# A change to a kernel

A Trainium2 kernel in Tile for eight cores. Each change is traced through the code before it is run; then its result is given, and at the end why.

## The inputs

From the reference program:

~~~python
D_MODEL = 1024
BATCH = 1
SEQ = 2048
DEPTH = 1
DELTA_HEAD_DIM = 128
DELTA_WIDTH = D_MODEL // 2
N_DELTA_HEADS = DELTA_WIDTH // DELTA_HEAD_DIM
SHORT_CONV = 5
CHUNK = 64
POOL_WINDOWS = (2, 4, 8, 16)
N_POOL_GROUPS = len(POOL_WINDOWS)
POOL_WIDTH = D_MODEL - DELTA_WIDTH
POOL_GROUP_DIM = POOL_WIDTH // N_POOL_GROUPS
MIX_WIDTH = DELTA_WIDTH + POOL_WIDTH
IN_COLS = 4 * DELTA_WIDTH + 4 * N_DELTA_HEADS + POOL_WIDTH
N_EXPERTS = 16
EC_CAPACITY = 2
EXPERT_FF = 2 * D_MODEL
RMS_EPS = 1e-6
kernel_name = 'hybrid_deltanet_pool_ecmoe_encoder'
_drawn_inputs = setup_float32
def setup_float32(seed: int = 0) -> dict:
    key = jax.random.key(0)
    ks = jax.random.split(key, 20)
    H = N_DELTA_HEADS
    nrm = lambda k, shape, fan_in: jax.random.normal(k, shape, jnp.float32) * (fan_in ** -0.5)
    gain = lambda k, shape: 1.0 + 0.02 * jax.random.normal(k, shape, jnp.float32)
    def dt_bias(k):
        dt = jnp.exp(jax.random.uniform(k, (DEPTH, H), jnp.float32, math.log(1e-3), math.log(1e-1)))
        return dt + jnp.log(-jnp.expm1(-dt))
    return {
        'x': jax.random.normal(ks[0], (BATCH, SEQ, D_MODEL), jnp.float32),
        'norm_mix_w': gain(ks[1], (DEPTH, D_MODEL)),
        'w_in': nrm(ks[2], (DEPTH, D_MODEL, IN_COLS), D_MODEL),
        'conv_w': nrm(ks[3], (DEPTH, SHORT_CONV, 3 * DELTA_WIDTH), SHORT_CONV),
        'a_log_fwd': jnp.log(jax.random.uniform(ks[4], (DEPTH, H), jnp.float32, 1.0, 16.0)),
        'dt_bias_fwd': dt_bias(ks[5]),
        'a_log_bwd': jnp.log(jax.random.uniform(ks[6], (DEPTH, H), jnp.float32, 1.0, 16.0)),
        'dt_bias_bwd': dt_bias(ks[7]),
        'head_norm_w': gain(ks[8], (DEPTH, DELTA_HEAD_DIM)),
        'pool_w': nrm(ks[9], (DEPTH, N_POOL_GROUPS, POOL_GROUP_DIM, POOL_GROUP_DIM), POOL_GROUP_DIM),
        'pool_scale': gain(ks[10], (DEPTH, POOL_WIDTH)),
        'w_out': nrm(ks[11], (DEPTH, MIX_WIDTH, D_MODEL), MIX_WIDTH),
        'norm_ffn_w': gain(ks[12], (DEPTH, D_MODEL)),
        'router_w': nrm(ks[13], (DEPTH, D_MODEL, N_EXPERTS), D_MODEL),
        'expert_w_gate': nrm(ks[14], (DEPTH, N_EXPERTS, D_MODEL, EXPERT_FF), D_MODEL),
        'expert_w_up': nrm(ks[15], (DEPTH, N_EXPERTS, D_MODEL, EXPERT_FF), D_MODEL),
        'expert_w_down': nrm(ks[16], (DEPTH, N_EXPERTS, EXPERT_FF, D_MODEL), EXPERT_FF),
        'norm_final_w': gain(ks[17], (D_MODEL,)),
    }
def setup_float32(seed=0):
    import zlib
    import numpy as np
    out = dict(_drawn_inputs(seed))
    spreads = {}
    factors = {'norm_mix_w': 3.033,
     'a_log_fwd': 3.184,
     'head_norm_w': 5.873,
     'pool_scale': 4.106,
     'norm_ffn_w': 4.433,
     'norm_final_w': 2.876}
    for name, (base, spread) in spreads.items():
        noise = np.random.default_rng([zlib.crc32(name.encode()), seed]).standard_normal(out[name].shape)
        drawn = base * np.exp(spread * noise) if base else spread * noise
        out[name] = __import__('jax').numpy.asarray(drawn.astype(out[name].dtype))
    for name, factor in factors.items():
        out[name] = (out[name] * factor).astype(out[name].dtype)
    return out
def setup_inputs():
    return {k: jnp.asarray(v).astype(jnp.bfloat16) for k, v in setup_float32(0).items()}
~~~

## The kernel

This version passes the check below. Parts that the changes do not touch are left out, as marked.

~~~python
import numpy as np
from concourse import mybir, bass
BF = mybir.dt.bfloat16
F32 = mybir.dt.float32
H16 = mybir.dt.float16
U32 = mybir.dt.uint32
ALU = mybir.AluOpType
ACT = mybir.ActivationFunctionType
AX = mybir.AxisListType
C8 = ("core_a", "core_b", "hbm")
GROUPS = [list(range(8))]
EPS = 1e-6
OFFSET = 7
NSET = 3
NWA, NWB = 2, 7
def input_shard_spec():
    w = (None, C8, None, None)
    return {"expert_w_gate": w, "expert_w_up": w, "expert_w_down": w}
def _consts():
    i = np.arange(128)
    row, col = i[:, None], i[None, :]
    lev = np.zeros((128, 7, 128), np.float32)
    for n, s in enumerate([1, 2, 4, 8, 16, 32, 64]):
        lev[:, n, :] = ((row // (2 * s)) == (col // (2 * s))) & ((row // s) % 2 == 1) & ((col // s) % 2 == 0)
    halo = np.ones((8, 16, 1), np.float32)
    halo[0, :8] = 0
    halo[7, 8:] = 0
    pw = np.zeros((3, 272, 4, 256), np.float32)
    for v, blk in enumerate((0, 1, 7)):
        for g, w in enumerate((2, 4, 8, 16)):
            lo, hi = w // 2, w - w // 2 - 1
            for j in range(256):
                t = 256 * blk + j
                a, b = max(t - lo, 0), min(t + hi + 1, 2048)
                pw[v, a - 256 * blk + 8:b - 256 * blk + 8, g, j] = 1.0 / (b - a)
                pw[v, j + 8, g, j] -= 1.0
    pw = pw.reshape(3, 272, 1024)
    pos = np.zeros((128, 16, 2), np.float32)
    for c in range(16):
        pos[:, c, 0] = 2 * i + c % 2
        pos[:, c, 1] = c // 2
    rev = np.eye(128)[::-1]
    ij = np.concatenate([np.eye(128), rev], 1)
    misc = np.zeros((128, 256 + 128 + 32 + 896), np.float32)
    misc[:, 0:256] = np.arange(256)[None]
    misc[:, 256:384] = (row < col)
    misc[:, 384:416] = pos.reshape(128, 32)
    misc[:, 416:1312] = lev.reshape(128, 896)
    f = np.zeros((128, 4, 128), np.float32)
    f[:, 0] = rev
    f[:, 1] = row <= col
    f[:, 2] = np.where(col >= row, 1e30, 0.0)
    sgn = np.tile(np.repeat([1.0, -1.0, 1.0, -1.0], 4)[None], (128, 1))
    f[:, 3, 0:16] = sgn
    return dict(ij=ij.astype(np.float16), cf=f.reshape(128, 512).astype(np.float32), halo=halo, pw=pw.astype(np.float16), misc=misc.astype(np.float16))
def kernel(tc, ins, outs):
    nc = tc.nc
    V, S, G, PE = nc.vector, nc.scalar, nc.gpsimd, nc.tensor
    cst = _consts()
    ij_d = nc.inline_tensor(cst["ij"], name="identrev")
    cf_d = nc.inline_tensor(cst["cf"], name="cfmask")
    halo_d = nc.inline_tensor(cst["halo"], name="haloflag")
    pw_d = nc.inline_tensor(cst["pw"], name="poolwin")
    misc_d = nc.inline_tensor(cst["misc"], name="miscc")
    hall_d = nc.dram_tensor("hall", [2048, 1024], H16)
    acc_d = [nc.dram_tensor(f"acc{e}", [2048, 1024], BF) for e in range(2)]
    pid = nc.partition_id()
    dirv = pid // 4
    with tc.sbuf_pool(name="sb", bufs=1) as sb, tc.psum_pool(name="ps", bufs=1) as ps:
        pool_st = tc.sbuf_pool(name="pst", bufs=1, side="right", reuse_waits="tile")
        sst = pool_st.__enter__()
        pool_u = tc.sbuf_pool(name="pu", bufs=1, reuse_waits="tile")
        su = pool_u.__enter__()
        pool_ab = tc.sbuf_pool(name="pab", bufs=1, reuse_waits="tile")
        sab = pool_ab.__enter__()
        pool_a1 = tc.sbuf_pool(name="pa1", bufs=1, reuse_waits="tile")
        sa1 = pool_a1.__enter__()
        Bz, Zz = [], []
        for lst, nm in ((Bz, "Bz"), (Zz, "Zz")):
            for j in range(NSET):
                lst.append(sst.tile([128, 6, 4, 128], H16, name=f"{nm}{j}"))
        S.preload_act_table_set("natural_log_exp_and_others")
        mh = sb.tile([128, 8], F32, name="mh")
        V.memset(mh[:], -0.5)
        epst = sb.tile([128, 1], F32, name="epst")
        V.memset(epst[:], EPS)
        def rsq(ap):
            G.tensor_tensor(out=ap, in0=ap, in1=mh[0:ap.shape[0], 0:ap.shape[1]], op=ALU.pow)
        def rsq_act(ap, n):
            S.activation(out=ap, in_=ap, func=ACT.Ln, scale=1.0 / n, bias=epst[0:ap.shape[0], :])
            S.activation(out=ap, in_=ap, func=ACT.Exp, scale=-0.5)
        def big(shape=(128, 512), dt=F32):
            return ps.tile(list(shape), dt, name="big", tag="big", bufs=5)
        x = ins["x"][0]
        xt = sb.tile([128, 2, 1024], BF, name="xt")
        xv = x[bass.ds(pid * 256, 256), :].rearrange("(i p) d -> p i d", p=128)
        xh = sa1.tile([16, 1024], BF, name="xh")
        ij = sb.tile([128, 256], H16, name="ij")
        ident, rev = ij[:, 0:128], ij[:, 128:256]
        vec = sb.tile([68, 128], BF, name="vec")
        hflag = sb.tile([16, 1], F32, name="hflag")
        nc.sync.dma_start(out=xt[:, 0, :], in_=xv[:, 0, :])
        nc.scalar.dma_start(out=ij[:], in_=ij_d[:, :])
        nc.sync.dma_start(out=xh[0:8, :], in_=x[bass.ds((pid * 256 + 2040) % 2048, 8), :])
        nc.sync.dma_start(out=xh[8:16, :], in_=x[bass.ds((pid * 256 + 256) % 2048, 8), :])
        nc.scalar.dma_start(out=vec[60:68, :], in_=ins["norm_mix_w"].rearrange("o (c p) -> (o c) p", p=128))
        nc.sync.dma_start(out=xt[:, 1, :], in_=xv[:, 1, :])
        nc.scalar.dma_start(out=vec[0:60, :], in_=ins["conv_w"][0].rearrange("s (c p) -> (s c) p", p=128))
        nc.scalar.dma_start(out=hflag[:], in_=halo_d[bass.ds(pid, 1), :, :].rearrange("o p f -> (o p) f"))
        alog = sa1.tile([128, 8], BF, name="alog")
        dtb = sa1.tile([128, 2, 2, 4], BF, name="dtb")
# ... lines 112 to 115 left out
        win = [(su if j >= 4 else sa1 if j < 3 else sab).tile([128, 8, n], BF, name=f"win{j}") for j, n in enumerate((512, 16, 512, 512, 512, 512))]
        wi = ins["w_in"][0].rearrange("(k p) c -> p k c", p=128)
        cols = (512, 2048, 0, 1024, 1536, 2064)
        for j, a in enumerate(cols):
            nc.sync.dma_start(out=win[j][:], in_=wi[:, :, a:a + win[j].shape[2]])
        wk, wab, wq, wv, wz, wu = win
        cf = sb.tile([128, 4, 128], F32, name="cf")
        G.dma_start(out=cf[:].rearrange("p a b -> p (a b)"), in_=cf_d[:, :])
        revf, trif = cf[:, 0, :], cf[:, 1, :]
        for j in range(NSET):
            for t in (Bz[j], Zz[j]):
                G.memset(t[:].rearrange("p l c s -> p (l c s)"), 0.0)
        misc = sb.tile([128, 1312], H16, name="misc")
        G.dma_start(out=misc[:], in_=misc_d[:, :])
        iota, tris, pos = misc[:, 0:256], misc[:, 256:384], misc[:, 384:416]
        lev = misc[:, 416:1312].rearrange("p (l s) -> p l s", l=7)
        vec2 = sb.tile([13, 128], BF, name="vec2")
        G.dma_start(out=vec2[0:8, :], in_=ins["norm_ffn_w"].rearrange("o (c p) -> (o c) p", p=128))
        G.dma_start(out=vec2[8:9, :], in_=ins["head_norm_w"][:, :])
        G.dma_start(out=vec2[9:13, :], in_=ins["pool_scale"].rearrange("o (c p) -> (o c) p", p=128))
        rwt = sb.tile([128, 8, 16], BF, name="rwt")
        poolw = sb.tile([128, 4, 128], BF, name="poolw")
        pwin = su.tile([128, 3, 1024], H16, name="pwin")
        nc.sync.dma_start(out=poolw[:], in_=ins["pool_w"][0].rearrange("g c d -> c g d"))
        edge = (pid + 6) // 7 + pid // 7
        nc.sync.dma_start(out=pwin[:, 0:2, :], in_=pw_d[bass.ds(edge, 1), 0:256, :].rearrange("o (a p) f -> p (o a) f", p=128))
        nc.sync.dma_start(out=pwin[0:16, 2, :], in_=pw_d[bass.ds(edge, 1), 256:272, :].rearrange("o p f -> p (o f)"))
        nc.sync.dma_start(out=rwt[:], in_=ins["router_w"][0].rearrange("(k p) e -> p k e", p=128))
        ones_b = sb.tile([128, 128], H16, name="ones_b")
        V.memset(ones_b[:], 1.0)
        ones_f = sb.tile([128, 128], F32, name="ones_f")
        V.memset(ones_f[:], 1.0)
        ident_b = sb.tile([128, 128], BF, name="ident_b")
        def keep_warm(n):
            warm = big((128, 128))
            for j in range(n):
                PE.matmul(warm[:], lhsT=ones_b[:], rhs=ones_b[:], start=True, stop=True)
        E_ = mybir.EngineType
        man0 = tc.manual_schedule(engines={E_.PE, E_.Activation, E_.DVE})
        man0.__enter__()
        keep_warm(32)
        vecT = sb.tile([128, 68], F32, name="vecT")
        wmix = vecT[:, 60:68]
        diag = sab.tile([128, 60, 128], H16, name="diag")
        def diags(wch):
            for h in range(4):
                for s in range(5):
                    j = 12 * s + 4 * wch + h
                    V.tensor_scalar(out=diag[:, j, :], in0=ident, scalar1=vecT[:, j:j + 1], scalar2=None, op0=ALU.mult)
        junk = sb.tile([128, 1024], BF, name="junk")
        junk2 = sa1.tile([128, 1024], BF, name="junk2")
        ss = sa1.tile([128, 4], F32, name="ss")
        V.memset(ss[:], 1.0)
        xn = sa1.tile([128, 2, 1024], H16, name="xn")
        xnh = sa1.tile([16, 1024], H16, name="xnh")
        xT = su.tile([128, 8, 272], H16, name="xT")
        S.activation(out=junk[:], in_=xt[:, 0, :], func=ACT.Square, accum_out=ss[:, 0:1])
        rsq_act(ss[:, 0:1], 1024)
        V.scalar_tensor_tensor(out=junk2[:], in0=xt[:, 1, :], scalar=1.0, in1=xt[:, 1, :], op0=ALU.mult, op1=ALU.mult, accum_out=ss[:, 1:2])
# ... lines 175 to 179 left out
        S.activation(out=junk[0:16, :], in_=xh[:], func=ACT.Square, accum_out=ss[0:16, 2:3])
        rsq_act(ss[0:16, 2:3], 1024)
        xps = [big((128, 8, 128), H16) for i in range(3)]
        def norm_x(i):
            V.tensor_scalar(out=xn[:, i, :], in0=xt[:, i, :], scalar1=ss[:, i:i + 1], scalar2=None, op0=ALU.mult)
            for k in range(8):
                PE.transpose(xps[i][:, k, :], xn[:, i, 128 * k:128 * k + 128], ident)
        def scale_x(i):
            V.tensor_tensor(out=xT[:, :, 8 + 128 * i:136 + 128 * i], in0=xps[i][:], in1=wmix.unsqueeze(2).broadcast_to([128, 8, 128]), op=ALU.mult)
        norm_x(0)
        norm_x(1)
        V.tensor_tensor(out=ss[0:16, 2:3], in0=ss[0:16, 2:3], in1=hflag[:], op=ALU.mult)
# ... lines 192 to 198 left out
        V.tensor_tensor(out=xT[:, :, 0:8], in0=p[:, :, 0:8], in1=wmix.unsqueeze(2).broadcast_to([128, 8, 8]), op=ALU.mult)
        V.tensor_tensor(out=xT[:, :, 264:272], in0=p[:, :, 8:16], in1=wmix.unsqueeze(2).broadcast_to([128, 8, 8]), op=ALU.mult)
        keep_warm(6)
        Mg = sab.tile([128, 8, 2, 2], F32, name="Mg")
        nea = sa1.tile([128, 8], F32, name="nea")
        sp = sa1.tile([128, 3, 2, 16], F32, name="sp")
        gb = sa1.tile([128, 2, 2, 2, 4], F32, name="gb")
# ... lines 206 to 223 left out
        def gate_beta_rev():
            p = big((128, 2, 2, 4))
            PE.matmul(p[:], lhsT=revf, rhs=gb[:, :, 1], start=True, stop=True)
            for i in range(2):
                V.tensor_copy(Mg[:, 4:8, 1 - i].rearrange("p h w -> p w h"), p[:, i])
        Mk = sab.tile([128, 8, 2, 256], H16, name="Mk")
        Mq = sab.tile([128, 8, 2, 256], H16, name="Mq")
        pr = sab.tile([128, 12, 260], H16, name="pr")
        ssq = sab.tile([128, 2, 2, 4], F32, name="ssq")
        def proj(wch, w, hs):
            for h in hs:
                ct = 4 * wch + h
                p = big((128, 260))
                for k in range(8):
                    PE.matmul(p[:], lhsT=w[:, k, 128 * h:128 * h + 128], rhs=xT[:, k, 6:266], start=(k == 0), stop=(k == 7))
                if h % 2:
                    S.copy(pr[:, ct, :], p[:])
                else:
                    V.tensor_copy(pr[:, ct, :], p[:])
        def conv(wch, i, out):
            p = big()
            for h in range(4):
                ct = 4 * wch + h
                for s in range(5):
                    PE.matmul(p[:, 128 * h:128 * h + 128], lhsT=pr[:, ct, 128 * i + s:128 * i + s + 128], rhs=diag[:, 12 * s + ct, :], start=(s == 0), stop=(s == 4))
            S.activation(out=out, in_=p[:].rearrange("p (h d) -> p h d", h=4), func=ACT.Silu)
        def reverse(Mx, i, eng):
            p = big((128, 4, 128))
            PE.matmul(p[:], lhsT=rev, rhs=Mx[:, 0:4, i, 128:256], start=True, stop=True)
            if eng is S:
                S.copy(Mx[:, 4:8, 1 - i, 128:256], p[:])
            else:
                V.tensor_copy(Mx[:, 4:8, 1 - i, 128:256], p[:])
        sls = {}
        def conv_norm(wch):
            q = 1 if wch == 0 else 0
            for i in range(2):
                t = sab.tile([128, 4, 128], H16, name="sl", bufs=4)
                conv(wch, i, t[:])
                sls[wch, i] = t
                for h in range(4):
                    V.scalar_tensor_tensor(out=junk[:, 128 * h:128 * h + 128], in0=t[:, h, :], scalar=1.0, in1=t[:, h, :], op0=ALU.mult, op1=ALU.mult, accum_out=ssq[:, q, i, h:h + 1])
            sv = ssq[:, q].rearrange("p i h -> p (i h)")
            V.tensor_scalar(out=sv, in0=sv, scalar1=EPS, scalar2=None, op0=ALU.add)
            rsq(sv)
        def scale_t(wch, Mx):
            q = 1 if wch == 0 else 0
            for i in range(2):
                if q:
                    qn = sab.tile([128, 4, 128], H16, name="qn", bufs=2)
# ... lines 274 to 287 left out
        zs = sb.tile([128, 2, 512], H16, name="zs")
        def zproj(i):
            p = big()
            for k in range(8):
                PE.matmul(p[:], lhsT=xT[:, k, 8 + 128 * i:136 + 128 * i], rhs=wz[:, k, :], start=(k == 0), stop=(k == 7))
            zt_ = su.tile([128, 512], F32, name="zt_", bufs=1)
            S.activation(out=zt_[:], in_=p[:], func=ACT.Tanh, scale=0.5)
            V.scalar_tensor_tensor(out=zs[:, i, :], in0=zt_[:], scalar=1.0, in1=p[:], op0=ALU.add, op1=ALU.mult)
# ... lines 296 to 309 left out
        stk = sst.tile([128, 8, 512], H16, name="stk")
        stq = sst.tile([128, 8, 512], H16, name="stq")
        stg = sst.tile([128, 8, 4], F32, name="stg")
        def send(pairs):
            with tc.collective(replica_groups=GROUPS, shared_outs=[d[:] for d, _ in pairs], sems=len(pairs)) as cc:
                for (dst, src), sem in zip(pairs, cc.sems):
                    n = cc.remote_dma_broadcast_einops(dst[:], src[:].rearrange("p s i w -> p s (i w)"), remote_sem=sem, rearrange="R p S f -> S p R f")
                for (dst, src), sem in zip(pairs, cc.sems):
                    cc.wait_inc(sem, n, acquire=[dst[:]])
        send([(stg, Mg), (stk, Mk)])
        conv_norm(0)
# ... lines 321 to 327 left out
        G16 = sb.tile([128, 16, 2], F32, name="G16")
# ... lines 329 to 331 left out
        maskb = sb.tile([128, 128], BF, name="maskb")
# ... lines 333 to 336 left out
        gg = sb.tile([128, 3, 16], F32, name="gg")
        V.tensor_copy(gg[:, 0, :], pg[:, 0, :])
        V.tensor_copy(gg[:, 2, :], pg[:, 1, :])
        V.tensor_tensor(out=gg[:, 1, :], in0=gg[:, 2, :], in1=gg[:, 0, :], op=ALU.subtract)
        eg = sb.tile([128, 3, 16], F32, name="eg")
        S.activation(out=eg[:], in_=gg[:], func=ACT.Exp)
        eg16 = sb.tile([128, 16], H16, name="eg16")
        V.tensor_copy(eg16[:], eg[:, 0, :])
        bw = sb.tile([128, 2, 16], F32, name="bw")
        V.tensor_scalar(out=bw[:, 1, :], in0=G16[:, :, 1], scalar1=-1.0, scalar2=None, op0=ALU.mult)
        V.tensor_tensor(out=bw[:, 0, :], in0=bw[:, 1, :], in1=eg[:, 0, :], op=ALU.mult)
# ... lines 348 to 350 left out
        def rows(gi):
            prow = big((128, 4, 128))
            for c in range(4):
                n = 4 * gi + c
                PE.matmul(prow[:, c, :], lhsT=G16[:, n, 0:1].broadcast_to([128, 128]), rhs=trif, start=True, stop=False)
                PE.matmul(prow[:, c, :], lhsT=ident_b[:], rhs=maskb[:], start=False, stop=True)
            E = sb.tile([128, 4, 128], H16, name="E", bufs=3)
            for c in range(4):
                n = 4 * gi + c
                S.activation(out=E[:, c, :], in_=prow[:, c, :], func=ACT.Exp, scale=-1.0, bias=gg[:, 0, n:n + 1])
            return E
# ... lines 362 to 364 left out
        vecT2 = sb.tile([128, 13], F32, name="vecT2")
        V.tensor_copy(vecT2[:], v2ps[:, 0:13])
        wffn = vecT2[:, 0:8]
        whead = sb.tile([128, 1], F32, name="whead")
        V.tensor_scalar(out=whead[:], in0=vecT2[:, 8:9], scalar1=0.5, scalar2=None, op0=ALU.mult)
        wpool = vecT2[:, 9:13]
        ocT = sb.tile([128, 8, 256], H16, name="ocT")
        ut = su.tile([128, 3, 512], H16, name="ut")
        pd = su.tile([128, 4, 256], H16, name="pd")
        def filler():
# ... lines 375 to 385 left out
            for g in range(4):
                p = big((128, 256))
                for j in range(3):
                    m = 128 if j < 2 else 16
                    PE.matmul(p[:], lhsT=ut[0:m, j, 128 * g:128 * g + 128], rhs=pwin[0:m, j, 256 * g:256 * g + 256], start=(j == 0), stop=(j == 2))
                S.copy(pd[:, g, :], p[:])
                if g % 2:
                    yield
            for g in range(4):
# ... lines 395 to 397 left out
                if g % 2:
                    yield
        pool_a1.__exit__(None, None, None)
        pool_ab.__exit__(None, None, None)
        pool_w = tc.sbuf_pool(name="pw", bufs=1, reuse_waits="tile")
        sw = pool_w.__enter__()
        wout = sw.tile([128, 8, 1024], BF, name="wout")
        pool_c = tc.sbuf_pool(name="pc", bufs=1, side="right", reuse_waits="tile")
        sc = pool_c.__enter__()
        Qg = []
        for gi in range(4):
            t = sc.tile([128, 4, 256], H16, name=f"Qg{gi}")
            for b in range(2):
                nc.sync.dma_start(out=t[:, 2 * b:2 * b + 2, :].rearrange("p i w -> p (i w)"), in_=stq[:].rearrange("p r f -> p (r f)")[:, bass.ds(slot_of[2 * gi + b] * 512, 512)])
            Qg.append(t)
        nc.sync.dma_start(out=wout[:], in_=ins["w_out"][0].rearrange("(k p) c -> p k c", p=128))
        zt = sw.tile([128, 1024], BF, name="zt")
        G.memset(zt[:], 0.0)
        for e in range(2):
            nc.sync.dma_start(out=acc_d[e][:, :].rearrange("(a p) d -> p a d", p=128), in_=zt[:].unsqueeze(1).broadcast_to([128, 16, 1024]))
        wsrc = []
        for e in range(2):
            for f4 in range(4):
                for nm in ("gate", "up"):
                    wsrc.append(ins["expert_w_" + nm][0, e].rearrange("(k p) f -> p k f", p=128)[:, :, 512 * f4:512 * f4 + 512])
            for f4 in range(4):
                wsrc.append(ins["expert_w_down"][0, e].rearrange("(k p) f -> p k f", p=128)[:, 4 * f4:4 * f4 + 4, :])
        wtile = []
        def load_w():
            j = len(wtile)
            if j < 24:
                if j % (NWA + NWB) < NWA:
                    t = sw.tile([128, 4096], BF, name="wt", tag="wt", bufs=NWA)
                else:
                    t = sw2.tile([128, 4096], BF, name="wt2", tag="wt2", bufs=NWB)
                nc.sync.dma_start(out=t[:].rearrange("p (k f) -> p k f", k=8 if j % 12 < 8 else 4), in_=wsrc[j])
                wtile.append(t)
        for j in range(NWA):
            load_w()
        o_all = sb.tile([128, 8, 256], H16, name="o_all")
        def half(ap, l, odd):
            return ap.rearrange("p c (b two s) -> p c b two s", two=2, s=2 ** l)[:, :, :, odd, :]
        res = {}
        def group(gi):
# ... lines 442 to 444 left out
            E = Es[gi]
            Bs, Zs = Bz[gi % NSET], Zz[gi % NSET]
            n0 = 4 * gi
            K, Q = sc.tile([128, 4, 256], H16, name="K", bufs=NSET), Qg[gi]
            for b in range(2):
                V.tensor_copy(K[:, 2 * b:2 * b + 2, :].rearrange("p i w -> p (i w)"), stk[:].rearrange("p r f -> p (r f)")[:, bass.ds(slot_of[2 * gi + b] * 512, 512)])
            kt = lambda c: K[:, c, 0:128]
            kk_ = lambda c: K[:, c, 128:256]
# ... lines 453 to 456 left out
            L = sc.tile([128, 4, 128], H16, name="L", bufs=2)
# ... lines 458 to 460 left out
            T = sc.tile([128, 4, 128], H16, name="T", bufs=NSET)
# ... lines 462 to 469 left out
            TT = sc.tile([128, 4, 128], H16, name="TT", bufs=NSET)
            S.copy(TT[:], pt[:])
            yield
            for l in range(1, 7):
                B, Z = Bs[:, l - 1], Zs[:, l - 1]
# ... lines 475 to 481 left out
                if l < 6:
# ... lines 483 to 491 left out
                    if l == 1:
                        kd = sc.tile([128, 4, 128], H16, name="kd", bufs=NSET)
                        for c in range(4):
                            G.tensor_scalar(out=kd[:, c, :], in0=kk_(c), scalar1=eg[:, 1, n0 + c:n0 + c + 1], scalar2=None, op0=ALU.mult)
                    if l == 2:
                        kw = sc.tile([128, 4, 128], H16, name="kw", bufs=2)
                        for c in range(4):
                            V.tensor_scalar(out=kw[:, c, :], in0=kk_(c), scalar1=bw[:, 0, n0 + c:n0 + c + 1], scalar2=None, op0=ALU.mult)
                    if l == 3:
# ... lines 501 to 504 left out
                        et = sc.tile([128, 4, 128], H16, name="et", bufs=2)
                        S.copy(et[:], pet[:])
                    if l == 4:
# ... lines 508 to 510 left out
                        ER = sc.tile([128, 4, 128], H16, name="ER", bufs=2)
                        S.copy(ER[:], per[:])
                        vb = sc.tile([128, 4, 128], H16, name="vb", bufs=NSET)
                        for c in range(4):
                            V.tensor_scalar(out=vb[:, c, :], in0=Q[:, c, 128:256], scalar1=G16[:, n0 + c, 1:2], scalar2=None, op0=ALU.mult)
                    if l == 5:
# ... lines 517 to 519 left out
                        A = sc.tile([128, 4, 128], H16, name="A", bufs=NSET)
                        V.tensor_tensor(out=A[:], in0=pqk[:], in1=et[:], op=ALU.mult)
                        qe = sc.tile([128, 4, 128], H16, name="qe", bufs=NSET)
# ... lines 523 to 532 left out
            wT = sc.tile([128, 4, 128], H16, name="wT", bufs=NSET)
            S.copy(wT[:], pw[:])
            res[gi] = (TT, wT, kd, vb, A, qe)
        def scan():
            S_b = S_f = None
            for n in range(16):
# ... lines 539 to 543 left out
                p4 = ps.tile([128, 2, 128], F32, name="p4", tag="p4", bufs=2)
                po = ps.tile([128, 128], F32, name="po", tag="po", bufs=1)
# ... lines 546 to 550 left out
                vn = sc.tile([128, 128], H16, name="vn", bufs=2)
# ... lines 552 to 555 left out
                if n < 15:
                    Sn_b = sc.tile([128, 128], H16, name="S_b", bufs=2)
                    Sn_f = sc.tile([128, 128], F32, name="S_f", bufs=2)
                    for t in (Sn_b, Sn_f):
                        if first:
                            V.tensor_copy(t[:], pS)
                        else:
                            V.scalar_tensor_tensor(out=t[:], in0=S_f[:], scalar=eg[:, 2, n:n + 1], in1=pS, op0=ALU.mult, op1=ALU.add)
                dst = o_all[:].rearrange("p r f -> p (r f)")[:, bass.ds(slot_of[n // 2] * 256 + 128 * (n % 2), 128)]
                S.copy(dst, po[:])
                S_b, S_f = Sn_b, Sn_f
                yield True
        live, sg, fl, rnd, nxt = [], scan(), filler(), 0, 0
        done = False
        while not done:
# ... lines 571 to 580 left out
            rnd += 1
        man2.__exit__(None, None, None)
        pool_c.__exit__(None, None, None)
        pool_st.__exit__(None, None, None)
        pool_w2 = tc.sbuf_pool(name="pw2", bufs=1, reuse_waits="tile")
        sw2 = pool_w2.__enter__()
        for j in range(NWB):
            load_w()
        pool_h = tc.sbuf_pool(name="ph", bufs=1, side="right", reuse_waits="tile")
        sh_ = pool_h.__enter__()
        pool_d = tc.sbuf_pool(name="pd", bufs=1, side="right", reuse_waits="tile")
        sc = pool_d.__enter__()
        oo = sc.tile([128, 8, 256], H16, name="oo")
        with tc.collective(replica_groups=GROUPS, shared_outs=[oo[:]], sems=1) as cc:
            (recv,) = cc.sems
            n = cc.remote_dma_broadcast_einops(oo[:], o_all[:], remote_sem=recv, rearrange="R p S f -> S p R f")
            cc.wait_inc(recv, n, acquire=[oo[:]])
        h_t = sh_.tile([128, 2, 1024], F32, name="h_t")
        hn = sh_.tile([128, 2, 1024], H16, name="hn")
        hs = sh_.tile([128, 4], F32, name="hs")
        rwf = sc.tile([128, 8, 16], F32, name="rwf")
        rws = sc.tile([128, 2, 8, 16], BF, name="rws")
        V.tensor_tensor(out=rwf[:], in0=rwt[:], in1=wffn.unsqueeze(2).broadcast_to([128, 8, 16]), op=ALU.mult)
        V.tensor_copy(rws[:, 0], rwf[:])
        V.tensor_tensor(out=rws[:, 1], in0=rwf[:], in1=rws[:, 0], op=ALU.subtract)
        r8 = sc.tile([128, 8], F32, name="r8")
        pos_ = []
        for i in range(2):
# ... lines 609 to 612 left out
            for h in range(4):
                S.activation(out=junk[:, 0:128], in_=p[:, h, :], func=ACT.Square, accum_out=r8[:, 4 * i + h:4 * i + h + 1])
        rsq_act(r8[:], 128)
        pws = {}
        for i in range(2):
            for dh in range(2):
                p = big()
                pws[i, dh] = p
                for k in range(4, 8):
                    PE.matmul(p[:], lhsT=ocT[:, k, 128 * i:128 * i + 128], rhs=wout[:, k, 512 * dh:512 * dh + 512], start=(k == 4), stop=False)
        for i in range(2):
            og = sc.tile([128, 4, 128], H16, name="og", bufs=2)
            for h in range(4):
                V.scalar_tensor_tensor(out=og[:, h, :], in0=pos_[i][:, h, :], scalar=r8[:, 4 * i + h:4 * i + h + 1], in1=zs[:, i, 128 * h:128 * h + 128], op0=ALU.mult, op1=ALU.mult)
            pt = ps.tile([128, 4, 128], H16, name="p4", tag="p4", bufs=2)
# ... lines 628 to 630 left out
        hT = sc.tile([128, 8, 256], H16, name="hT")
        h16 = sc.tile([128, 2, 1024], H16, name="h16")
        lg = sc.tile([128, 2, 16], F32, name="lg")
        mx = sb.tile([128, 4], F32, name="mx")
        for i in range(2):
# ... lines 636 to 641 left out
            pt = ps.tile([128, 8, 128], H16, name="p4", tag="p4", bufs=2)
# ... lines 643 to 653 left out
        V.tensor_reduce(out=mx[:, 0:2], in_=lg[:], axis=AX.X, op=ALU.max)
        for i in range(2):
            V.tensor_scalar(out=lg[:, i, :], in0=lg[:, i, :], scalar1=mx[:, i:i + 1], scalar2=None, op0=ALU.subtract)
            le = sc.tile([128, 16], F32, name="le", bufs=2)
            S.activation(out=le[:], in_=lg[:, i, :], func=ACT.Exp, accum_out=mx[:, 2 + i:3 + i])
        S.activation(out=mx[:, 2:4], in_=mx[:, 2:4], func=ACT.Ln)
        lp = sc.tile([128, 8, 2, 2], F32, name="lp")
        for i in range(2):
            V.tensor_scalar(out=lp[:, :, i, :], in0=lg[:, i, :].rearrange("p (s e) -> p s e", e=2), scalar1=mx[:, 2 + i:3 + i], scalar2=-104.0, op0=ALU.subtract, op1=ALU.max)
        LP = sb.tile([128, 8, 4], F32, name="LP")
        with tc.collective(replica_groups=GROUPS, shared_outs=[LP[:]], sems=1) as cc:
            (recv,) = cc.sems
            n = cc.remote_dma_broadcast_einops(LP[:], lp[:].rearrange("p s i e -> p s (i e)"), remote_sem=recv, rearrange="R p S f -> S p R f")
            cc.wait_inc(recv, n, acquire=[LP[:]])
        hv = hall_d[:, :].rearrange("(q two) d -> q (two d)", two=2)
        with tc.collective(replica_groups=GROUPS, shared_outs=[hv], sems=1) as cc:
            (recv,) = cc.sems
            n = cc.remote_dma_broadcast_einops(hv, hn[:].rearrange("p i d -> p (i d)"), remote_sem=recv, repeat="R p f -> S (R p) f")
            cc.wait_inc(recv, n, acquire=[hv])
        Lc = LP[:].rearrange("p r (i e) -> p (r i) e", e=2)
        lo = sc.tile([128, 2], F32, name="lo")
        V.memset(lo[:], -104.0)
        thr = sc.tile([128, 2, 32], F32, name="thr")
        cmp = sc.tile([128, 16, 2, 32], H16, name="cmp")
        ge = sc.tile([128, 2, 32], F32, name="ge")
        js = sc.tile([128, 2], F32, name="js")
# ... lines 680 to 693 left out
        hi = sc.tile([128, 2], F32, name="hi")
        V.tensor_scalar(out=hi[:], in0=lo[:], scalar1=step, scalar2=None, op0=ALU.add)
        mm = sc.tile([128, 2, 2, 16], H16, name="mm")
        for e in range(2):
            V.tensor_scalar(out=mm[:, 0, e, :], in0=Lc[:, :, e], scalar1=hi[:, e:e + 1], scalar2=None, op0=ALU.is_ge)
            V.tensor_scalar(out=mm[:, 1, e, :], in0=Lc[:, :, e], scalar1=lo[:, e:e + 1], scalar2=None, op0=ALU.is_ge)
        V.tensor_tensor(out=mm[:, 1], in0=mm[:, 1], in1=mm[:, 0], op=ALU.subtract)
        pc = big((128, 128))
        mmf = mm[:].rearrange("p a e c -> p (a e c)")
        PE.matmul(pc[:, 0:64], lhsT=tris, rhs=mmf, start=True, stop=True)
        PE.matmul(pc[:, 64:128], lhsT=ones_b[:], rhs=mmf, start=True, stop=True)
        tot = sc.tile([128, 4, 16], F32, name="tot")
        cum = sc.tile([128, 4, 16], F32, name="cum")
        zero = sc.tile([128, 16], F32, name="zero")
        V.memset(zero[:], 0.0)
        V.tensor_copy(tot[:].rearrange("p a c -> p (a c)"), pc[:, 64:128])
        for a in range(4):
            V.tensor_tensor_scan(out=cum[:, a, :], data0=tot[:, a, :], data1=zero[:], initial=0.0, op0=ALU.add, op1=ALU.add)
        sl_ = sc.tile([128, 4, 16], F32, name="slot4")
        V.tensor_tensor(out=sl_[:], in0=cum[:], in1=tot[:], op=ALU.subtract)
        V.tensor_tensor(out=sl_[:].rearrange("p a c -> p (a c)"), in0=pc[:, 0:64], in1=sl_[:].rearrange("p a c -> p (a c)"), op=ALU.add)
        for e in range(2):
            V.tensor_scalar(out=sl_[:, 2 + e, :], in0=sl_[:, 2 + e, :], scalar1=cum[:, e, 15:16], scalar2=None, op0=ALU.add)
        V.tensor_scalar(out=sl_[:], in0=sl_[:], scalar1=-1000.0, scalar2=None, op0=ALU.add)
        V.tensor_tensor(out=sl_[:], in0=sl_[:], in1=mm[:].rearrange("p a e c -> p (a e) c"), op=ALU.mult)
        slot = sc.tile([128, 2, 16], F32, name="slot")
        V.tensor_tensor(out=slot[:], in0=sl_[:, 0:2, :], in1=sl_[:, 2:4, :], op=ALU.add)
        V.tensor_scalar(out=slot[:], in0=slot[:], scalar1=1000.0, scalar2=None, op0=ALU.add)
        gp = sc.tile([128, 2, 16], F32, name="gp")
        S.activation(out=gp[:], in_=Lc.rearrange("p c e -> p e c"), func=ACT.Exp)
        vals = sc.tile([128, 2, 16, 4], H16, name="vals")
        for e in range(2):
            V.tensor_copy(vals[:, e, :, 0:2], pos.rearrange("p (c two) -> p c two", two=2))
        V.tensor_copy(vals[:, :, :, 2], gp[:])
        V.tensor_tensor(out=vals[:, :, :, 3], in0=gp[:], in1=vals[:, :, :, 2], op=ALU.subtract)
        idx = sb.tile([128, 4], U32, name="idx")
        gate = sb.tile([128, 4], F32, name="gate")
        for e in range(2):
            oh = sc.tile([128, 16, 256], H16, name="oh")
            for c in range(16):
                V.tensor_scalar(out=oh[:, c, :], in0=iota, scalar1=slot[:, e, c:c + 1], scalar2=None, op0=ALU.is_equal)
            for s in range(2):
                j = 2 * e + s
                pi = big((128, 4))
                for c in range(16):
                    PE.matmul(pi[:, 0:4], lhsT=oh[:, c, 128 * s:128 * s + 128], rhs=vals[:, e, c, :], start=(c == 0), stop=(c == 15))
                iv = sc.tile([128, 4], F32, name="iv", bufs=2)
                V.tensor_copy(iv[:], pi[:, 0:4])
                V.scalar_tensor_tensor(out=idx[:, j:j + 1], in0=iv[:, 1:2], scalar=256.0, in1=iv[:, 0:1], op0=ALU.mult, op1=ALU.add)
                V.tensor_tensor(out=gate[:, j:j + 1], in0=iv[:, 2:3], in1=iv[:, 3:4], op=ALU.add)
        pool_d.__exit__(None, None, None)
        pool_e = tc.sbuf_pool(name="pe", bufs=1, side="right")
        se = pool_e.__enter__()
        wfin = se.tile([128, 1024], BF, name="wfin")
        nc.scalar.dma_start(out=wfin[:], in_=ins["norm_final_w"][None, :].partition_broadcast(128))
        for e in range(2):
            xsT = se.tile([128, 8, 256], H16, name="xsT", bufs=1)
            for s in range(2):
                xs = se.tile([128, 1024], H16, name="xs", bufs=2)
                G.indirect_dma_start(out=xs[:], out_offset=None, in_=hall_d[:, :], in_offset=bass.IndirectOffsetOnAxis(ap=idx[:, 2 * e + s:2 * e + s + 1], axis=0))
                pt = big((128, 8, 128), H16)
                for k in range(8):
                    PE.transpose(pt[:, k, :], xs[:, 128 * k:128 * k + 128], ident)
                V.tensor_tensor(out=xsT[:, :, 128 * s:128 * s + 128], in0=pt[:], in1=wffn.unsqueeze(2).broadcast_to([128, 8, 128]), op=ALU.mult)
            hh = se.tile([128, 16, 256], BF, name="hh", bufs=1)
            for f4 in range(4):
                wg = wtile[12 * e + 2 * f4][:].rearrange("p (k f) -> p k f", k=8)
                wu = wtile[12 * e + 2 * f4 + 1][:].rearrange("p (k f) -> p k f", k=8)
                for fo in range(4):
                    f = 4 * f4 + fo
                    pgt = big((128, 256))
                    for k in range(8):
                        PE.matmul(pgt[:], lhsT=wg[:, k, 128 * fo:128 * fo + 128], rhs=xsT[:, k, :], start=(k == 0), stop=(k == 7))
                    pu = big((128, 256))
                    for k in range(8):
                        PE.matmul(pu[:], lhsT=wu[:, k, 128 * fo:128 * fo + 128], rhs=xsT[:, k, :], start=(k == 0), stop=(k == 7))
                    sg = se.tile([128, 256], BF, name="sg", bufs=2)
                    S.activation(out=sg[:], in_=pgt[:], func=ACT.Silu)
                    V.tensor_tensor(out=hh[:, f, :], in0=pu[:], in1=sg[:], op=ALU.mult)
                load_w()
                load_w()
            for s in range(2):
                y = se.tile([128, 1024], BF, name="y", bufs=2)
                for dh in range(2):
                    py = big()
                    for f in range(16):
                        PE.matmul(py[:], lhsT=hh[:, f, 128 * s:128 * s + 128], rhs=wtile[12 * e + 8 + f // 4][:, 1024 * (f % 4) + 512 * dh:1024 * (f % 4) + 512 * dh + 512], start=(f == 0), stop=(f == 15))
                    V.tensor_scalar(out=y[:, 512 * dh:512 * dh + 512], in0=py[:], scalar1=gate[:, 2 * e + s:2 * e + s + 1], scalar2=None, op0=ALU.mult)
                G.indirect_dma_start(out=acc_d[e][:, :], out_offset=bass.IndirectOffsetOnAxis(ap=idx[:, 2 * e + s:2 * e + s + 1], axis=0), in_=y[:], in_offset=None)
            for j in range(4):
                load_w()
            mo = se.tile([128, 2048], BF, name=f"mo{e}")
            av_ = acc_d[e][:, :].rearrange("(q two) d -> q (two d)", two=2)
            with tc.collective(replica_groups=GROUPS, shared_outs=[mo[:]], shared_ins=[av_], sems=1) as cc:
                (recv,) = cc.sems
                n = cc.remote_dma_broadcast_einops(mo[:], av_, remote_sem=recv, reduce="R (S p) f -> S p f", op=ALU.add)
                cc.wait_inc(recv, n, acquire=[mo[:]], acquire_for_writing=[av_])
            V.tensor_tensor(out=h_t[:].rearrange("p i d -> p (i d)"), in0=h_t[:].rearrange("p i d -> p (i d)"), in1=mo[:], op=ALU.add)
        fo_ = se.tile([128, 2, 1024], BF, name="fo")
        for i in range(2):
            S.activation(out=junk[:], in_=h_t[:, i, :], func=ACT.Square, accum_out=hs[:, 2 + i:3 + i])
            V.tensor_scalar(out=hs[:, 2 + i:3 + i], in0=hs[:, 2 + i:3 + i], scalar1=1.0 / 1024, scalar2=EPS, op0=ALU.mult, op1=ALU.add)
            rsq(hs[:, 2 + i:3 + i])
            V.scalar_tensor_tensor(out=fo_[:, i, :], in0=h_t[:, i, :], scalar=hs[:, 2 + i:3 + i], in1=wfin[:], op0=ALU.mult, op1=ALU.mult)
        pool_w2.__exit__(None, None, None)
        pool_w.__exit__(None, None, None)
        pool_w = tc.sbuf_pool(name="pf", bufs=1)
        fin = pool_w.__enter__().tile([128, 8, 2048], BF, name="fin")
        with tc.collective(replica_groups=GROUPS, shared_outs=[fin[:]], sems=1) as cc:
            (recv,) = cc.sems
            n = cc.remote_dma_broadcast_einops(fin[:], fo_[:].rearrange("p i d -> p (i d)"), remote_sem=recv, repeat="R p f -> S p R f")
            cc.wait_inc(recv, n, acquire=[fin[:]])
        nc.sync.dma_start(out=outs[0][0].rearrange("(r i p) d -> p (r i) d", i=2, p=128), in_=fin[:].rearrange("p r (i d) -> p (r i) d", i=2))
        pool_e.__exit__(None, None, None)
        pool_h.__exit__(None, None, None)
        pool_w.__exit__(None, None, None)
        pool_u.__exit__(None, None, None)
~~~

## The check

Each version is built for the chip and then run in the instruction-level simulator with its race detector on. The run must end, and the outputs must be finite and agree with the reference within bounds. A version can fail by a data race, a semaphore race, a deadlock, NaN or inf, wrong values, a read of memory that it has not written, or a refusal by the build. The simulator fills memory that was never written with NaN and refuses most reads of bytes that still belong to an earlier tile. Tile gives a tile its slot at its first write; tiles of one tag take their slots in the order in which the code first writes them, while other ready work may be reordered; a deadlock over slots is found when the kernel is built.

## Change 1, to the kernel above

~~~diff
--- before.py
+++ after.py
@@ -1,5 +1,6 @@
 import numpy as np
 from concourse import mybir, bass
+from concourse.libnrt import PhysicalAddress, get_dma_mask_from_physical, logical_to_physical_core_id
 BF = mybir.dt.bfloat16
 F32 = mybir.dt.float32
 H16 = mybir.dt.float16
@@ -35,6 +36,7 @@
                 pw[v, a - 256 * blk + 8:b - 256 * blk + 8, g, j] = 1.0 / (b - a)
                 pw[v, j + 8, g, j] -= 1.0
     pw = pw.reshape(3, 272, 1024)
+    base = np.tile(256.0 * np.arange(8).reshape(8, 1, 1), (1, 128, 1))
     pos = np.zeros((128, 16, 2), np.float32)
     for c in range(16):
         pos[:, c, 0] = 2 * i + c % 2
@@ -52,7 +54,7 @@
     f[:, 2] = np.where(col >= row, 1e30, 0.0)
     sgn = np.tile(np.repeat([1.0, -1.0, 1.0, -1.0], 4)[None], (128, 1))
     f[:, 3, 0:16] = sgn
-    return dict(ij=ij.astype(np.float16), cf=f.reshape(128, 512).astype(np.float32), halo=halo, pw=pw.astype(np.float16), misc=misc.astype(np.float16))
+    return dict(ij=ij.astype(np.float16), cf=f.reshape(128, 512).astype(np.float32), halo=halo, base=base.astype(np.float32), pw=pw.astype(np.float16), misc=misc.astype(np.float16))
 def kernel(tc, ins, outs):
     nc = tc.nc
     V, S, G, PE = nc.vector, nc.scalar, nc.gpsimd, nc.tensor
@@ -60,17 +62,18 @@
     ij_d = nc.inline_tensor(cst["ij"], name="identrev")
     cf_d = nc.inline_tensor(cst["cf"], name="cfmask")
     halo_d = nc.inline_tensor(cst["halo"], name="haloflag")
+    base_d = nc.inline_tensor(cst["base"], name="tokbase")
     pw_d = nc.inline_tensor(cst["pw"], name="poolwin")
     misc_d = nc.inline_tensor(cst["misc"], name="miscc")
     hall_d = nc.dram_tensor("hall", [2048, 1024], H16)
-    acc_d = [nc.dram_tensor(f"acc{e}", [2048, 1024], BF) for e in range(2)]
+    acc_d = nc.dram_tensor("acc", [2048, 1024], BF)
     pid = nc.partition_id()
     dirv = pid // 4
     with tc.sbuf_pool(name="sb", bufs=1) as sb, tc.psum_pool(name="ps", bufs=1) as ps:
+        pool_u = tc.sbuf_pool(name="pu", bufs=1, side="right", reuse_waits="tile")
+        su = pool_u.__enter__()
         pool_st = tc.sbuf_pool(name="pst", bufs=1, side="right", reuse_waits="tile")
         sst = pool_st.__enter__()
-        pool_u = tc.sbuf_pool(name="pu", bufs=1, reuse_waits="tile")
-        su = pool_u.__enter__()
         pool_ab = tc.sbuf_pool(name="pab", bufs=1, reuse_waits="tile")
         sab = pool_ab.__enter__()
         pool_a1 = tc.sbuf_pool(name="pa1", bufs=1, reuse_waits="tile")
@@ -129,6 +132,8 @@
         G.dma_start(out=misc[:], in_=misc_d[:, :])
         iota, tris, pos = misc[:, 0:256], misc[:, 256:384], misc[:, 384:416]
         lev = misc[:, 416:1312].rearrange("p (l s) -> p l s", l=7)
+        base = sb.tile([128, 1], F32, name="base")
+        G.dma_start(out=base[:], in_=base_d[bass.ds(pid, 1), :, :].rearrange("o p f -> (o p) f"))
         vec2 = sb.tile([13, 128], BF, name="vec2")
         G.dma_start(out=vec2[0:8, :], in_=ins["norm_ffn_w"].rearrange("o (c p) -> (o c) p", p=128))
         G.dma_start(out=vec2[8:9, :], in_=ins["head_norm_w"][:, :])
@@ -413,8 +418,7 @@
         nc.sync.dma_start(out=wout[:], in_=ins["w_out"][0].rearrange("(k p) c -> p k c", p=128))
         zt = sw.tile([128, 1024], BF, name="zt")
         G.memset(zt[:], 0.0)
-        for e in range(2):
-            nc.sync.dma_start(out=acc_d[e][:, :].rearrange("(a p) d -> p a d", p=128), in_=zt[:].unsqueeze(1).broadcast_to([128, 16, 1024]))
+        nc.sync.dma_start(out=acc_d[:, :].rearrange("(a p) d -> p a d", p=128), in_=zt[:].unsqueeze(1).broadcast_to([128, 16, 1024]))
         wsrc = []
         for e in range(2):
             for f4 in range(4):
@@ -582,6 +586,7 @@
         man2.__exit__(None, None, None)
         pool_c.__exit__(None, None, None)
         pool_st.__exit__(None, None, None)
+        pool_u.__exit__(None, None, None)
         pool_w2 = tc.sbuf_pool(name="pw2", bufs=1, reuse_waits="tile")
         sw2 = pool_w2.__enter__()
         for j in range(NWB):
@@ -728,6 +733,8 @@
         V.tensor_tensor(out=vals[:, :, :, 3], in0=gp[:], in1=vals[:, :, :, 2], op=ALU.subtract)
         idx = sb.tile([128, 4], U32, name="idx")
         gate = sb.tile([128, 4], F32, name="gate")
+        tid = sb.tile([128, 2], F32, name="tid")
+        tall = sb.tile([128, 8, 2], F32, name="tall")
         for e in range(2):
             oh = sc.tile([128, 16, 256], H16, name="oh")
             for c in range(16):
@@ -739,8 +746,14 @@
                     PE.matmul(pi[:, 0:4], lhsT=oh[:, c, 128 * s:128 * s + 128], rhs=vals[:, e, c, :], start=(c == 0), stop=(c == 15))
                 iv = sc.tile([128, 4], F32, name="iv", bufs=2)
                 V.tensor_copy(iv[:], pi[:, 0:4])
+                if e:
+                    V.scalar_tensor_tensor(out=tid[:, s:s + 1], in0=iv[:, 1:2], scalar=256.0, in1=iv[:, 0:1], op0=ALU.mult, op1=ALU.add)
                 V.scalar_tensor_tensor(out=idx[:, j:j + 1], in0=iv[:, 1:2], scalar=256.0, in1=iv[:, 0:1], op0=ALU.mult, op1=ALU.add)
                 V.tensor_tensor(out=gate[:, j:j + 1], in0=iv[:, 2:3], in1=iv[:, 3:4], op=ALU.add)
+        with tc.collective(replica_groups=GROUPS, shared_outs=[tall[:]], sems=1) as cc:
+            (recv,) = cc.sems
+            n = cc.remote_dma_broadcast_einops(tall[:], tid[:], remote_sem=recv, repeat="R p f -> S p R f")
+            cc.wait_inc(recv, n, acquire=[tall[:]])
         pool_d.__exit__(None, None, None)
         pool_e = tc.sbuf_pool(name="pe", bufs=1, side="right")
         se = pool_e.__enter__()
@@ -772,39 +785,82 @@
                     V.tensor_tensor(out=hh[:, f, :], in0=pu[:], in1=sg[:], op=ALU.mult)
                 load_w()
                 load_w()
+            if e:
+                break
             for s in range(2):
-                y = se.tile([128, 1024], BF, name="y", bufs=2)
+                y = se.tile([128, 1024], BF, name="y", bufs=1)
                 for dh in range(2):
                     py = big()
                     for f in range(16):
                         PE.matmul(py[:], lhsT=hh[:, f, 128 * s:128 * s + 128], rhs=wtile[12 * e + 8 + f // 4][:, 1024 * (f % 4) + 512 * dh:1024 * (f % 4) + 512 * dh + 512], start=(f == 0), stop=(f == 15))
                     V.tensor_scalar(out=y[:, 512 * dh:512 * dh + 512], in0=py[:], scalar1=gate[:, 2 * e + s:2 * e + s + 1], scalar2=None, op0=ALU.mult)
-                G.indirect_dma_start(out=acc_d[e][:, :], out_offset=bass.IndirectOffsetOnAxis(ap=idx[:, 2 * e + s:2 * e + s + 1], axis=0), in_=y[:], in_offset=None)
+                G.indirect_dma_start(out=acc_d[:, :], out_offset=bass.IndirectOffsetOnAxis(ap=idx[:, 2 * e + s:2 * e + s + 1], axis=0), in_=y[:], in_offset=None)
             for j in range(4):
                 load_w()
-            mo = se.tile([128, 2048], BF, name=f"mo{e}")
-            av_ = acc_d[e][:, :].rearrange("(q two) d -> q (two d)", two=2)
+            mo = se.tile([128, 2048], BF, name="mo")
+            av_ = acc_d[:, :].rearrange("(q two) d -> q (two d)", two=2)
             with tc.collective(replica_groups=GROUPS, shared_outs=[mo[:]], shared_ins=[av_], sems=1) as cc:
                 (recv,) = cc.sems
                 n = cc.remote_dma_broadcast_einops(mo[:], av_, remote_sem=recv, reduce="R (S p) f -> S p f", op=ALU.add)
                 cc.wait_inc(recv, n, acquire=[mo[:]], acquire_for_writing=[av_])
             V.tensor_tensor(out=h_t[:].rearrange("p i d -> p (i d)"), in0=h_t[:].rearrange("p i d -> p (i d)"), in1=mo[:], op=ALU.add)
-        fo_ = se.tile([128, 2, 1024], BF, name="fo")
-        for i in range(2):
-            S.activation(out=junk[:], in_=h_t[:, i, :], func=ACT.Square, accum_out=hs[:, 2 + i:3 + i])
-            V.tensor_scalar(out=hs[:, 2 + i:3 + i], in0=hs[:, 2 + i:3 + i], scalar1=1.0 / 1024, scalar2=EPS, op0=ALU.mult, op1=ALU.add)
-            rsq(hs[:, 2 + i:3 + i])
-            V.scalar_tensor_tensor(out=fo_[:, i, :], in0=h_t[:, i, :], scalar=hs[:, 2 + i:3 + i], in1=wfin[:], op0=ALU.mult, op1=ALU.mult)
+        V.tensor_scalar(out=tall[:], in0=tall[:], scalar1=base[:], scalar2=None, op0=ALU.subtract)
+        mine = se.tile([128, 8, 2, 256], BF, name="mine")
+        for r in range(8):
+            for s in range(2):
+                V.tensor_scalar(out=mine[:, r, s, :].rearrange("q (i p) -> q i p", i=2), in0=iota.rearrange("q (p i) -> q i p", i=2), scalar1=tall[:, r, s:s + 1], scalar2=None, op0=ALU.is_equal)
+        S.preload_act_table_set("natural_log_exp_and_others")
+        yp = [se.tile([128, 512], BF, name=f"yp{j}") for j in range(4)]
+        ya = [se.tile([128, 8, 512], BF, name=f"ya{j}") for j in range(4)]
+        for j in range(4):
+            dh, s = j // 2, j % 2
+            py = big()
+            for f in range(16):
+                PE.matmul(py[:], lhsT=hh[:, f, 128 * s:128 * s + 128], rhs=wtile[20 + f // 4][:, 1024 * (f % 4) + 512 * dh:1024 * (f % 4) + 512 * dh + 512], start=(f == 0), stop=(f == 15))
+            V.tensor_scalar(out=yp[j][:], in0=py[:], scalar1=gate[:, 2 + s:3 + s], scalar2=None, op0=ALU.mult)
+        with tc.collective(replica_groups=GROUPS, shared_outs=[t[:] for t in ya], sems=4) as cc:
+            for j in range(4):
+                n = cc.remote_dma_broadcast_einops(ya[j][:], yp[j][:], remote_sem=cc.sems[j], repeat="R p f -> S p R f")
+            for j in range(4):
+                cc.wait_inc(cc.sems[j], n, acquire=[ya[j][:]])
         pool_w2.__exit__(None, None, None)
         pool_w.__exit__(None, None, None)
-        pool_w = tc.sbuf_pool(name="pf", bufs=1)
-        fin = pool_w.__enter__().tile([128, 8, 2048], BF, name="fin")
-        with tc.collective(replica_groups=GROUPS, shared_outs=[fin[:]], sems=1) as cc:
-            (recv,) = cc.sems
-            n = cc.remote_dma_broadcast_einops(fin[:], fo_[:].rearrange("p i d -> p (i d)"), remote_sem=recv, repeat="R p f -> S p R f")
-            cc.wait_inc(recv, n, acquire=[fin[:]])
-        nc.sync.dma_start(out=outs[0][0].rearrange("(r i p) d -> p (r i) d", i=2, p=128), in_=fin[:].rearrange("p r (i d) -> p (r i) d", i=2))
+        pool_f = tc.sbuf_pool(name="pf", bufs=1)
+        fin = pool_f.__enter__().tile([128, 2, 7, 1024], BF, name="fin")
+        fo_ = se.tile([128, 2, 1024], BF, name="fo")
+        sq = se.tile([128, 2, 2], F32, name="sq")
+        for dh in range(2):
+            for i in range(2):
+                p = big()
+                for s in range(2):
+                    for r in range(8):
+                        PE.matmul(p[:], lhsT=mine[:, r, s, 128 * i:128 * i + 128], rhs=ya[2 * dh + s][:, r, :], start=(s + r == 0), stop=(s + r == 8))
+                hv_ = h_t[:, i, 512 * dh:512 * dh + 512]
+                V.tensor_tensor(out=hv_, in0=p[:], in1=hv_, op=ALU.add)
+                S.activation(out=junk[:, 0:512], in_=hv_, func=ACT.Square, accum_out=sq[:, i, dh:dh + 1])
+        for i in range(2):
+            V.tensor_tensor(out=sq[:, i, 0:1], in0=sq[:, i, 0:1], in1=sq[:, i, 1:2], op=ALU.add)
+            rsq_act(sq[:, i, 0:1], 1024)
+            V.scalar_tensor_tensor(out=fo_[:, i, :], in0=h_t[:, i, :], scalar=sq[:, i, 0:1], in1=wfin[:], op0=ALU.mult, op1=ALU.mult)
+        ov = outs[0][0].rearrange("(r i p) d -> p r i d", i=2, p=128)
+        with tc.collective(replica_groups=GROUPS, shared_outs=[fin[:]], sems=2) as cc:
+            for i in range(2):
+                for arm in tc.SwitchCoreId([E_.Pool], n=128):
+                    rank = arm.logical % 8
+                    chip = arm.logical - rank
+                    if rank:
+                        dst = logical_to_physical_core_id(chip)
+                        pa = PhysicalAddress.from_phys(dst)
+                        cc.remote_dma(fin[:, i, rank - 1, :], fo_[:, i, :], remote_sem=cc.sems[i], pid=pa.pnc, routing_id=pa.rid, dma_engine_mask=get_dma_mask_from_physical(arm.pa.phys, dst))
+                    else:
+                        if i == 0:
+                            cc.wait_entry_barrier(synchronizes=[fin[:]])
+                        n = sum(bin(get_dma_mask_from_physical(logical_to_physical_core_id(chip + r), arm.pa.phys)).count("1") for r in range(1, 8))
+                        cc.wait_inc(cc.sems[i], n, acquire=[fin[:, i]])
+        with tc.If(pid == 0):
+            for i in range(2):
+                nc.sync.dma_start(out=ov[:, 0, i, :], in_=fo_[:, i, :])
+                nc.sync.dma_start(out=ov[:, 1:8, i, :], in_=fin[:, i])
         pool_e.__exit__(None, None, None)
         pool_h.__exit__(None, None, None)
-        pool_w.__exit__(None, None, None)
-        pool_u.__exit__(None, None, None)
+        pool_f.__exit__(None, None, None)
~~~

### Trace

1. Hunks in order.
 - A new import from `concourse.libnrt`.
 - A constant `base`, shape (8,128,1), goes to DRAM as `base_d` and is loaded into an SBUF tile `base` [128,1].
 - `acc_d` becomes one DRAM tensor, zeroed once.
 - `pool_u` moves to the right side, under `pool_st`, and closes after the scan.
 - `tid` and `tall` are added, with a collective between them.
 - `break` for e=1; `y` has one buffer; one `mo`.
 - Expert 1 returns through `yp`, `ya` (four semaphores) and one-hot matmuls with `mine`.
 - The final gather goes to core 0 only, into `fin` [128,2,7,1024], with two semaphores and a per-core switch; the store sits under `tc.If(pid == 0)`.

2. Pool order. On the right, `pool_u`, `pool_st`, `pool_c` open in that order and close as `pool_c`, `pool_st`, `pool_u`. Then `pool_h`, `pool_d` open, `pool_d` closes, and `pool_e` opens. On the left, `pool_ab`, `pool_a1` close before `pool_w`, then `pool_w2`; both close before `pool_f`. Each side is a proper stack.

3. Is a `su` tile read after the new exit? The `su` tiles are `win4`, `win5`, `pwin`, `xT`, `zt_`, `ut`, `pd`. `zs` and `ocT`, read later, come from `sb`. The later `wu` is rebound to a `wtile`. The filler generator uses `ut` and `pd` and is partly left out, but it is driven in the scan loop above the exit. No printed later reader exists.

4. Space while `pool_e` and `pool_w2` coexist, rounding small tiles to 32 bytes.
 - `sb` printed tiles: 29,216 with `base`, `tid`, `tall`.
 - `pool_w`: 16,384+2,048+16,384 = 34,816. `pool_w2`: 7 x 8,192 = 57,344. `pool_h`: 12,320.
 - `pool_e`: `wfin` 2,048, `xsT` 4,096, `xs` 4,096, `hh` 8,192, `sg` 1,024, `y` 2,048, `mo` 4,096, `mine` 8,192, `yp` 4,096, `ya` 32,768, `fo` 4,096, `sq` 32 = 74,784.
 - Total 208,480. The Trainium skill gives 224 KiB less 16 KiB of descriptor scratch, about 208 KiB, so about 4,300 remain. `fo` and `sq` are first written after the weight pools close. The left-out lines could hold small `sb` tiles; the sum over printed lines fits. `fin` takes 28,672 in place of 92,160 of weight pools.

5. Weight tiles after `break`. Loads: 2+7 = 9 at the start, 8 in the f4 loop of e=0 makes 17, 4 more makes 21, and the e=1 f4 loop reaches 24. `wtile[20 + f // 4]` needs 20 to 23, all present before the break. Tile 21 takes the `wt2` slot of tile 12, whose matmuls are in f4=0, before that load call. Tile 23 takes the slot of 14, used in f4=1 before its load. No slot cycle.

6. Who writes `tid`? For e=1, s=0 and s=1 each write one column, both before the collective. Is the numbering right? `pos` gives 2i + c%2 and c//2, so a row is 256*rank + 2p + i. `hall_d` is filled through "(q two)" from `hn`, also row 256R + 2p + i. `mine` column 128i+p takes iota value 2p+i from the "(p i)" view and compares it with `tall` minus 256*pid. Middle example: rank 3, p=5, i=1 gives 768+11 = 779; minus 768 is 11, at column 133. Matmul block i=1 takes columns 128..255, so the result lands on partition 5, matching `h_t[5,1]`. Values up to 255 are exact in fp16, and the scalars are fp32.

7. Accumulation. `start=(s + r == 0)` holds only for s=0, r=0. `stop=(s + r == 8)` holds only for s=1, r=7, the sixteenth matmul. Output [128,512] fp32 is one bank. Operands are [128,128] and [128,512], both bf16. `ya[2 * dh + s]` matches `dh, s = j // 2, j % 2`, and `gate[:, 2 + s]` is expert 1. Each group has its own `big` tile, so no second group's clear can hit it.

8. Norm. `h_t` gets expert 0 from `mo`, then each half adds `p`. VectorE has one PSUM input and one SBUF input, which is legal. `accum_out` fills `sq[:, i, dh]` for all four pairs; the sum is taken after both halves, and `rsq_act` divides by 1024 with eps. This replaces the `hs` path with the same formula. The table preload only chooses a set; Ln, Exp and Square follow.

9. `acc_d`: zero, two scatters of e=0, one reduction with `acquire_for_writing`. Slots are 256 distinct tokens per expert, so no index repeats in a scatter. With one `y` buffer, s=1 waits for the s=0 scatter to finish reading. Expert 1 no longer touches it.

10. The `ya` collective: four destinations, four semaphores, a wait on each. Each data stream has its own semaphore, so one stream's increments cannot satisfy another's wait. `shared_outs` names all four tiles.

11. Final gather. Core r in 1..7 sends `fo_[:, i, :]` to slot `rank - 1`; core 0 waits for the sum of popcounts of masks from (sender, core 0). The sender uses the mask (own, `dst`), the same argument order. At sixteen engines that is 112 per semaphore, separately for i=0 and i=1, so increments of one half do not fill the other. Could a sender write into core 0's `fin` while weights are still read there? Core 0 sends nothing, and its arm states `wait_entry_barrier(synchronizes=[fin[:]])` once. Whether a sender's `remote_dma` waits on that barrier by itself is not shown; `shared_outs=[fin[:]]` is what names the tile. The Trainium skill does not say. This is the least certain ordering.

12. Store. `ov[:, 1:8, i, :]` is [128,7,1024], equal to `fin[:, i]`; `ov[:, 0, i, :]` takes core 0's `fo_`. Rank r at slot r-1 is row block r. Only core 0 writes the result, where all cores did before. Were every core's output compared, seven would be unwritten; no printed line says so, and the result is a full unsharded tensor on core 0. On other cores `fin` is never read, as the reads are inside the `If`.

13. Forecast. No printed line gives a certain fault: indices, shapes, counts and space close. The riskiest access is the remote write into core 0's `fin`, held by `shared_outs=[fin[:]]` with `wait_entry_barrier`; next is the output existing on core 0 only. A pass is expected, with doubt on those two.

Verdict before the run: it passes the check (chance of passing: 68 in 100).

### Result

The version passed the check.

## Why change 1 passed

A near version read memory that it had not written, or went out of bounds:

~~~text
concourse.bass_interp.WorkerFailure: Worker process crashed during simulation: 2 (exit code 1), 3 (exit code 1), 4 (exit code 1), 6 (exit code 1)
Worker 2 raised RuntimeError: Attempt to read data for sbuf tensor fin_3496 (id: 299) accessed memory that's potentially conflicting with
- wout_831 (line 409, id: 75)
(The other workers' errors are in this exception's `raised`, and on stderr.)
~~~

From that version to this one:

~~~diff
--- before.py
+++ after.py
@@ -809,5 +809,5 @@
         for r in range(8):
             for s in range(2):
-                V.tensor_scalar(out=mine[:, r, s, :], in0=iota, scalar1=tall[:, r, s:s + 1], scalar2=None, op0=ALU.is_equal)
+                V.tensor_scalar(out=mine[:, r, s, :].rearrange("q (i p) -> q i p", i=2), in0=iota.rearrange("q (p i) -> q i p", i=2), scalar1=tall[:, r, s:s + 1], scalar2=None, op0=ALU.is_equal)
         S.preload_act_table_set("natural_log_exp_and_others")
         yp = [se.tile([128, 512], BF, name=f"yp{j}") for j in range(4)]
@@ -858,7 +858,8 @@
                         n = sum(bin(get_dma_mask_from_physical(logical_to_physical_core_id(chip + r), arm.pa.phys)).count("1") for r in range(1, 8))
                         cc.wait_inc(cc.sems[i], n, acquire=[fin[:, i]])
-        for i in range(2):
-            nc.sync.dma_start(out=ov[:, 0, i, :], in_=fo_[:, i, :])
-            nc.sync.dma_start(out=ov[:, 1:8, i, :], in_=fin[:, i])
+        with tc.If(pid == 0):
+            for i in range(2):
+                nc.sync.dma_start(out=ov[:, 0, i, :], in_=fo_[:, i, :])
+                nc.sync.dma_start(out=ov[:, 1:8, i, :], in_=fin[:, i])
         pool_e.__exit__(None, None, None)
         pool_h.__exit__(None, None, None)
~~~

The most fragile place is the read of `fin`. Only the arm with `rank` equal to 0 receives it: there `cc.wait_inc(cc.sems[i], n, acquire=[fin[:, i]])` announces the count, and the other arms only send. `wait_inc` holds no engine; it makes core 0's later reads of `fin` wait for the count. After the join the largest total is taken and the other arms are padded to it, so a read after the join on a sending core is released with no data written. `fin` lies in `pool_f`, opened after `pool_w` closed, in bytes that held `wout`.

The near version ran both `ov` stores on every core. Workers 2, 3, 4 and 6 crashed; the one message printed, worker 2's, is of a read of `fin` where bytes were still `wout`'s. The message names the tiles, not the instruction, but the code reads `fin` only in `nc.sync.dma_start(out=ov[:, 1:8, i, :], in_=fin[:, i])`. Worker 1, core 0, the only one sent data into `fin`, is not in the list; neither are 5, 7 and 8, which were sent none.

`with tc.If(pid == 0):` keeps that read on the core that received the bytes. The other line that differs sets the column order of `mine`; it does not touch `fin` and cannot make or remove this fault. The rule, a tile is read only where it was written, comes from the message and the code. The pass is the simulator's; a chip was not run.

The trace in hindsight. The forecast was right. Step 12 decided it: "On other cores `fin` is never read, as the reads are inside the `If`". Step 13 still ranked the remote write and the output on core 0 only above it, and did not say what the `If` protects against.

Step 11 is loose in "core 0 waits for the sum": `cc.wait_inc` itself holds no engine here; core 0's later reads of `fin` wait. Its 112 holds only under its stated sixteen engines.

The sums of step 4, 208,480 and about 4,300 left, recount. The pass settles two doubts for the checker: the entry barrier's ordering of the writes into `fin`, and an output written on core 0 alone. Step 3 leaned on the partly left-out filler.

To carry over. When an all-to-all gather becomes a send to one core, check that every later read of the receive tile is confined to that core, because a wait announced in one switch arm and padded in the others brings no data to them.
